# A change to a kernel

A Trainium2 kernel in Tile. Each change is traced through the code before it is run; then its result is given, and at the end why.

## The reference

~~~python
import jax, jax.numpy as jnp
from jax import lax
import numpy as np
D_MODEL = 1024
BATCH = 1
SEQ = 256
DEPTH = 1
POOL_WIDTH = D_MODEL // 2
POOL_WINDOWS = (2, 4, 8, 16)
N_POOL_GROUPS = len(POOL_WINDOWS)
POOL_GROUP = POOL_WIDTH // N_POOL_GROUPS
N_HEADS = 8
HEAD_DIM = 64
ATTN_WIDTH = N_HEADS * HEAD_DIM
MOBA_BLOCK = 256
MOBA_TOPK = 3
Q_CHUNK = 32
D_FF = 4 * D_MODEL
N_BRANCHES = 2
IN_WIDTH = POOL_WIDTH + 3 * ATTN_WIDTH + N_BRANCHES * D_MODEL
EPS = 1e-6
NEG = -1e30
kernel_name = "hybrid_pool_moba_gated_block"
def rmsnorm(x, g):
    xf = x.astype(jnp.float32)
    y = xf * lax.rsqrt(jnp.mean(xf * xf, axis=-1, keepdims=True) + EPS) * g.astype(jnp.float32)
    return y.astype(x.dtype)
def alibi_slopes(n_heads):
    return jnp.asarray(2.0 ** (-8.0 * np.arange(1, n_heads + 1) / n_heads), dtype=jnp.float32)
def pool_mixer(p, pool_w, pool_scale):
    pf = p.astype(jnp.float32)
    B, S, _ = pf.shape
    cs = jnp.concatenate([jnp.zeros_like(pf[:, :1]), jnp.cumsum(pf, axis=1)], axis=1)
    t = jnp.arange(S)
    outs = []
    for g, w in enumerate(POOL_WINDOWS):
        sl = slice(g * POOL_GROUP, (g + 1) * POOL_GROUP)
        lo = jnp.maximum(t + 1 - w, 0)
        win_sum = cs[:, 1:, sl] - cs[:, lo, sl]
        count = jnp.minimum(t + 1, w).astype(jnp.float32)[None, :, None]
        outs.append(win_sum / count - pf[:, :, sl])
    y = jnp.stack(outs, axis=2)
    y = jnp.einsum('bsgc,gcd->bsgd', y, pool_w.astype(jnp.float32))
    y = y.reshape(B, S, POOL_WIDTH) * pool_scale.astype(jnp.float32)
    return y.astype(p.dtype)
def moba_attention(q, k, v):
    B, S, H, Dh = q.shape
    nb = -(-S // MOBA_BLOCK)
    s_pad = nb * MOBA_BLOCK
    qf = q.transpose(0, 2, 1, 3).astype(jnp.float32) * (HEAD_DIM ** -0.5)
    pad = ((0, 0), (0, 0), (0, s_pad - S), (0, 0))
    kf = jnp.pad(k.transpose(0, 2, 1, 3).astype(jnp.float32), pad)
    vf = jnp.pad(v.transpose(0, 2, 1, 3).astype(jnp.float32), pad)
    kb = kf.reshape(B, H, nb, MOBA_BLOCK, Dh)
    vb = vf.reshape(B, H, nb, MOBA_BLOCK, Dh)
    slope = alibi_slopes(H)[None, :, None, None]
    t = jnp.arange(S)
    qblk = t // MOBA_BLOCK
    k_sel = min(MOBA_TOPK, nb - 1)
    if k_sel > 0:
        kmean = jnp.mean(kb, axis=3)
        gate = jnp.einsum('bhsd,bhnd->bhsn', qf, kmean)
        past = jnp.arange(nb)[None, :] < qblk[:, None]
        gate = jnp.where(past[None, None], gate, NEG)
        _, sel = lax.top_k(gate, k_sel)
    else:
        sel = jnp.zeros((B, H, S, 0), dtype=jnp.int32)
    n_chunks = S // Q_CHUNK
    q_c = qf.reshape(B, H, n_chunks, Q_CHUNK, Dh).transpose(2, 0, 1, 3, 4)
    sel_c = sel.reshape(B, H, n_chunks, Q_CHUNK, k_sel).transpose(2, 0, 1, 3, 4)
    bi = jnp.arange(B)[:, None, None]
    hi = jnp.arange(H)[None, :, None]
    kpos_in = jnp.arange(MOBA_BLOCK)
    def chunk_attn(args):
        c, qc, selc = args
        tq = c * Q_CHUNK + jnp.arange(Q_CHUNK)
        own = (c * Q_CHUNK) // MOBA_BLOCK
        k_own = lax.dynamic_slice_in_dim(kf, own * MOBA_BLOCK, MOBA_BLOCK, axis=2)
        v_own = lax.dynamic_slice_in_dim(vf, own * MOBA_BLOCK, MOBA_BLOCK, axis=2)
        ks = own * MOBA_BLOCK + kpos_in
        dist = (tq[:, None] - ks[None, :]).astype(jnp.float32)
        s_own = jnp.einsum('bhqd,bhkd->bhqk', qc, k_own) - slope * dist[None, None]
        s_own = jnp.where((ks[None, :] <= tq[:, None])[None, None], s_own, NEG)
        scores = [s_own]
        idxs = []
        for j in range(k_sel):
            idx = selc[..., j]
            kg = kb[bi, hi, idx]
            kpos = idx[..., None] * MOBA_BLOCK + kpos_in
            d = (tq[None, None, :, None] - kpos).astype(jnp.float32)
            s = jnp.einsum('bhqd,bhqkd->bhqk', qc, kg) - slope * d
            s = jnp.where((idx < own)[..., None], s, NEG)
            scores.append(s)
            idxs.append(idx)
        p = jax.nn.softmax(jnp.concatenate(scores, axis=-1), axis=-1)
        out = jnp.einsum('bhqk,bhkd->bhqd', p[..., :MOBA_BLOCK], v_own)
        for j, idx in enumerate(idxs):
            vg = vb[bi, hi, idx]
            pj = p[..., (j + 1) * MOBA_BLOCK:(j + 2) * MOBA_BLOCK]
            out = out + jnp.einsum('bhqk,bhqkd->bhqd', pj, vg)
        return out
    out = lax.map(chunk_attn, (jnp.arange(n_chunks), q_c, sel_c))
    out = out.transpose(1, 0, 3, 2, 4).reshape(B, S, H * Dh)
    return out.astype(q.dtype)
def setup_inputs(seed: int = 0) -> dict:
    key = jax.random.key(seed)
    ks = jax.random.split(key, 16)
    f32 = jnp.float32
    def nrm(k, shape, fan_in):
        return jax.random.normal(k, shape, f32) * (fan_in ** -0.5)
    def gain(k, shape):
        return 1.0 + 0.02 * jax.random.normal(k, shape, f32)
    L = DEPTH
    return {
        "x": jax.random.normal(ks[0], (BATCH, SEQ, D_MODEL), f32),
        "norm_mix_pre": gain(ks[1], (L, D_MODEL)),
        "w_in": nrm(ks[2], (L, D_MODEL, IN_WIDTH), D_MODEL),
        "b_gate": 0.01 * jax.random.normal(ks[3], (L, N_BRANCHES * D_MODEL), f32),
        "pool_w": nrm(ks[4], (L, N_POOL_GROUPS, POOL_GROUP, POOL_GROUP), POOL_GROUP),
        "pool_scale": gain(ks[5], (L, POOL_WIDTH)),
        "w_branch_pool": nrm(ks[6], (L, POOL_WIDTH, D_MODEL), POOL_WIDTH),
        "w_branch_attn": nrm(ks[7], (L, ATTN_WIDTH, D_MODEL), ATTN_WIDTH),
        "w_out": nrm(ks[8], (L, D_MODEL, D_MODEL), D_MODEL),
        "norm_mix_post": gain(ks[9], (L, D_MODEL)),
        "norm_mlp_pre": gain(ks[10], (L, D_MODEL)),
        "w_up": nrm(ks[11], (L, D_MODEL, D_FF), D_MODEL),
        "w_down": nrm(ks[12], (L, D_FF, D_MODEL), D_FF),
        "norm_mlp_post": gain(ks[13], (L, D_MODEL)),
    }
def reference(x, norm_mix_pre, w_in, b_gate, pool_w, pool_scale, w_branch_pool, w_branch_attn, w_out,
              norm_mix_post, norm_mlp_pre, w_up, w_down, norm_mlp_post):
    B, S, _ = x.shape
    h = x
    o_q = POOL_WIDTH
    o_k = o_q + ATTN_WIDTH
    o_v = o_k + ATTN_WIDTH
    o_g = o_v + ATTN_WIDTH
    for l in range(DEPTH):
        u = rmsnorm(h, norm_mix_pre[l])
        z = u @ w_in[l]
        p = z[..., :o_q]
        q = z[..., o_q:o_k].reshape(B, S, N_HEADS, HEAD_DIM)
        k = z[..., o_k:o_v].reshape(B, S, N_HEADS, HEAD_DIM)
        v = z[..., o_v:o_g].reshape(B, S, N_HEADS, HEAD_DIM)
        g = z[..., o_g:] + b_gate[l]
        g_pool, g_attn = g[..., :D_MODEL], g[..., D_MODEL:]
        y_pool = pool_mixer(p, pool_w[l], pool_scale[l]) @ w_branch_pool[l]
        y_attn = moba_attention(q, k, v) @ w_branch_attn[l]
        m = jax.nn.sigmoid(g_pool) * y_pool + jax.nn.sigmoid(g_attn) * y_attn
        h = h + rmsnorm(m @ w_out[l], norm_mix_post[l])
        u2 = rmsnorm(h, norm_mlp_pre[l])
        a = jnp.square(jax.nn.relu(u2 @ w_up[l]))
        h = h + rmsnorm(a @ w_down[l], norm_mlp_post[l])
    return h
_drawn_inputs = setup_inputs
def setup_inputs(seed=0):
    import zlib
    import numpy as np
    out = dict(_drawn_inputs(seed))
    spreads = {}
    factors = {'norm_mix_pre': 3.095,
     'b_gate': 23.742,
     'pool_scale': 10.784,
     'norm_mix_post': 10.387,
     'norm_mlp_pre': 44.023,
     'norm_mlp_post': 54.194}
    for name, (base, spread) in spreads.items():
        noise = np.random.default_rng([zlib.crc32(name.encode()), seed]).standard_normal(out[name].shape)
        drawn = base * np.exp(spread * noise) if base else spread * noise
        out[name] = __import__('jax').numpy.asarray(drawn.astype(out[name].dtype))
    for name, factor in factors.items():
        out[name] = (out[name] * factor).astype(out[name].dtype)
    return out
~~~

## The kernel

This version passes the check below.

~~~python
from contextlib import ExitStack
import concourse.bass as bass
import concourse.tile as tile
from concourse import mybir
from concourse.masks import make_identity
from concourse._compat import with_exitstack
F32 = mybir.dt.float32
F32R = mybir.dt.float32r
BF16 = mybir.dt.bfloat16
AF = mybir.ActivationFunctionType
ALU = mybir.AluOpType
AX = mybir.AxisListType
ENG = mybir.EngineType
P = 128
D = 1024
S = 256
NT = S // P
KD = D // P
H = 8
DH = 64
PW = 512
AW = 512
NG = 4
DFF = 4096
EPS = 1e-6
QSCALE = DH ** -0.5
MASKED = -1e33
@with_exitstack
def hybrid_block(ctx: ExitStack, tc: tile.TileContext, x, norm_mix_pre, w_in, b_gate, pool_w, pool_scale,
                 w_branch_pool, w_branch_attn, w_out, norm_mix_post, norm_mlp_pre, w_up, w_down,
                 norm_mlp_post, out):
    nc = tc.nc
    ctx.enter_context(tc.manual_schedule(engines={ENG.PE, ENG.Activation, ENG.DVE, ENG.SP, ENG.Pool}))
    const = ctx.enter_context(tc.tile_pool(name="const", bufs=1))
    act = ctx.enter_context(tc.tile_pool(name="act", bufs=1))
    wraw = ctx.enter_context(tc.tile_pool(name="wraw", bufs=3))
    wspl = ctx.enter_context(tc.tile_pool(name="wspl", bufs=4))
    junk = ctx.enter_context(tc.tile_pool(name="junk", bufs=1))
    small = ctx.enter_context(tc.tile_pool(name="small", bufs=2))
    psum = ctx.enter_context(tc.tile_pool(name="psum", bufs=8, space=bass.MemoryType.PSUM))
    def bank(name):
        return psum.tile([P, 512], F32, tag="bank", name=name)
    mix = ExitStack()
    mixer = mix.enter_context(tc.tile_pool(name="mixer", bufs=1))
    fill = nc.const_aps.tensor(1.0, [P, P], BF16)
    busy = bank("busy")
    def keep_busy(n):
        for _ in range(n):
            nc.tensor.matmul(busy[:, 0:P], fill, fill, start=True, stop=True)
    keep_busy(26)
    eps = const.tile([P, 1], F32, name="eps")
    nc.vector.memset(eps, EPS)
    warm = const.tile([P, 1], F32, name="warm")
    nc.scalar.activation(warm, eps, AF.Sqrt)
    ident = const.tile([P, P], F32, name="ident")
    make_identity(nc, ident)
    class Block:
        def __init__(self, w, k0, nk, c0, n, name, by=None):
            self.w, self.k0, self.nk, self.c0, self.n, self.name, self.by = w, k0, nk, c0, n, name, by or nk
        def load(self, k=0):
            if k == 0:
                self.raw = wraw.tile([P, self.nk, self.n], F32, tag="raw", name=self.name + "_r")
            r0 = (self.k0 + k) * P
            nc.sync.dma_start(self.raw[:, k:k + self.by, :], self.w[
                r0:r0 + self.by * P, self.c0:self.c0 + self.n].rearrange("(k p) c -> p k c", p=P))
        def allot(self):
            self.hi = wspl.tile([P, self.nk, self.n], F32R, tag="hi", name=self.name + "_h")
            self.lo = wspl.tile([P, self.nk, self.n], F32R, tag="lo", name=self.name + "_l")
        def split_hi(self, k=0, eng=None):
            s = slice(k, k + self.by)
            if eng:
                eng.tensor_copy(self.hi[:, s, :], self.raw[:, s, :])
            else:
                nc.scalar.activation(self.hi[:, s, :], self.raw[:, s, :], AF.Copy)
        def split_lo(self, eng, k=0, c=slice(None)):
            s = slice(k, k + self.by)
            eng.tensor_tensor(self.lo[:, s, c], self.raw[:, s, c], self.hi[:, s, c].bitcast(F32), ALU.subtract)
        def split(self, shared):
            self.allot()
            for k in range(0, self.nk, self.by):
                self.split_piece(k, shared)
        def split_piece(self, k, shared, hi=None):
            cut = self.n * 11 // 16
            self.split_hi(k, hi)
            if shared:
                self.split_lo(nc.vector, k, slice(0, cut))
                self.split_lo(nc.gpsimd, k, slice(cut, self.n))
            else:
                self.split_lo(nc.vector, k)
        def load_all(self):
            for k in range(0, self.nk, self.by):
                self.load(k)
    NCH = DFF // 512
    order = []
    def group(w, c0, n, rows, name, by=None):
        nk = 2048 // n
        g = [Block(w, k0, nk, c0, n, f"{name}_{k0}", by) for k0 in range(rows.start, rows.stop, nk)]
        order.extend(g)
        return g
    all_k = range(0, KD)
    bv = [Block(w_in[0], k0, 4, PW + 2 * AW, 512, f"v_{k0}", by=1) for k0 in (0, 4)]
    bq = group(w_in[0], PW, 512, all_k, "q", by=2)
    bk = group(w_in[0], PW + AW, 512, all_k, "k")
    bp = group(w_in[0], 0, 512, all_k, "p")
    bg = [group(w_in[0], PW + 3 * AW + 512 * i, 512, all_k, f"g{i}") for i in range(4)]
    bb = [group(w[0], c * 512, 512, range(0, 4), f"b{n}{c}")
          for c in range(2) for n, w in (("p", w_branch_pool), ("a", w_branch_attn))]
    bo = group(w_out[0], 0, D, all_k, "o")
    bu, bd = [None] * NCH, [None] * NCH
    for j in (0, 1):
        bu[j] = group(w_up[0], j * 512, 512, all_k, f"up{j}")
    for j in range(NCH):
        bd[j] = group(w_down[0], 0, D, range(4 * j, 4 * j + 4), f"dn{j}")
        if j + 2 < NCH:
            bu[j + 2] = group(w_up[0], (j + 2) * 512, 512, all_k, f"up{j + 2}")
    done = [0, 0]
    shared = [b for g in bb + bg[0:3] + [bq, bp, bo, bu[0], bu[1]] for b in g]
    def load_next():
        if done[0] < len(order):
            order[done[0]].load_all()
            done[0] += 1
    def next_block():
        done[1] += 1
        return order[done[1] - 1]
    def split_next(n=1):
        for _ in range(n):
            if done[1] < len(order):
                b = next_block()
                b.split(b in shared)
                load_next()
    x_sb = act.tile([P, NT, D], F32, name="x_sb")
    def load_x(t, n):
        c = slice(n * 512, (n + 1) * 512)
        nc.sync.dma_start(x_sb[:, t, c], x[0, t * P:(t + 1) * P, c])
    class Columns:
        def __init__(self, name, parts, tag):
            self.name, self.parts = name, parts
            self.n = sum(n for _, n in parts)
            self.row = mixer.tile([self.n, P], F32, tag=tag, name=name + "_row")
            self.col = const.tile([P, self.n], F32, name=name + "_col")
        def load(self):
            at = 0
            for src, n in self.parts:
                nc.sync.dma_start(self.row[at:at + n, :], src[0].rearrange("(k p) -> k p", p=P))
                at += n
        def turn(self):
            ps = bank(self.name + "_ps")
            nc.tensor.transpose(ps[:, 0:self.n], self.row, ident[0:self.n, 0:self.n])
            nc.vector.tensor_copy(self.col, ps[:, 0:self.n])
        def __getitem__(self, k):
            return self.col[:, k:k + 1]
    g_mix = Columns("g_mix", [(norm_mix_pre, KD)], "oTh")
    others = Columns("others", [(norm_mlp_pre, KD), (pool_scale, NG), (b_gate, 16)], "oTl")
    G_MLP, P_SCALE, B_GATE = 0, KD, KD + NG
    load_x(0, 0)
    load_x(0, 1)
    g_mix.load()
    crossed = [0, 4, 1, 5, 2, 6, 3, 7]
    for k in crossed:
        bv[k // 4].load(k % 4)
    load_x(1, 0)
    load_x(1, 1)
    load_next()
    others.load()
    dist = const.tile([P, 384], F32, name="dist")
    nc.gpsimd.iota(dist[:, 0:256], pattern=[[1, 256]], base=-P, channel_multiplier=-1,
                   allow_small_or_imprecise_dtypes=True)
    nc.gpsimd.iota(dist[:, 256:384], pattern=[[1, P]], base=0, channel_multiplier=-1,
                   allow_small_or_imprecise_dtypes=True)
    nc.gpsimd.affine_select(out=dist[:, 0:256], in_=dist[:, 0:256], compare_op=ALU.is_ge, fill=MASKED,
                            base=P, pattern=[[-1, 256]], channel_multiplier=1)
    nc.gpsimd.affine_select(out=dist[:, 256:384], in_=dist[:, 256:384], compare_op=ALU.is_ge, fill=MASKED,
                            base=0, pattern=[[-1, P]], channel_multiplier=1)
    def mm3(ps, whl, rhl, start, stop):
        (wh, wl), (rh, rl) = whl, rhl
        nc.tensor.matmul(ps, wh, rh, start=start, stop=False, skip_group_check=True)
        nc.tensor.matmul(ps, wh, rl, start=False, stop=False, skip_group_check=True)
        nc.tensor.matmul(ps, wl, rh, start=False, stop=stop, skip_group_check=True)
    def mm3_wide(pss, xhl, whl, start, stop):
        (xh, xl), (wh, wl) = xhl, whl
        for n, ps in enumerate(pss):
            c = slice(n * 512, (n + 1) * 512)
            nc.tensor.matmul(ps, xh, wh[:, c], start=start, stop=False, skip_group_check=True)
            nc.tensor.matmul(ps, xh, wl[:, c], start=False, stop=False, skip_group_check=True)
        for n, ps in enumerate(pss):
            c = slice(n * 512, (n + 1) * 512)
            nc.tensor.matmul(ps, xl, wh[:, c], start=False, stop=stop, skip_group_check=True)
    def tokens(hl, k, t):
        c = slice(t * P, (t + 1) * P)
        return hl[0][:, k, c], hl[1][:, k, c]
    def wide(blocks, k):
        b = blocks[k // 2]
        return b.hi[:, k % 2, :], b.lo[:, k % 2, :]
    def narrow(blocks, k, c=slice(0, 512)):
        b = blocks[k // 4]
        return b.hi[:, k % 4, c], b.lo[:, k % 4, c]
    def two(ps):
        return ps.rearrange("p (n s) -> p n s", n=2)
    def halves():
        return [(n, slice(n * 512, (n + 1) * 512)) for n in range(2)]
    def sumsq_act(src, ss, scale=1.0):
        o = junk.tile([P, 512], BF16, name="scr_a")[:, 0:src.shape[1]]
        nc.scalar.activation(o, src, AF.Square, scale=scale, accum_out=ss)
    def sumsq_dve(src, ss):
        o = junk.tile([P, 512], BF16, name="scr_v")[:, 0:src.shape[1]]
        nc.vector.scalar_tensor_tensor(o, src, 1.0, src, op0=ALU.mult, op1=ALU.mult, accum_out=ss)
    def sumsq(src, ss):
        sumsq_act(src[:, 0:512], ss[:, 0:1])
        sumsq_act(src[:, 512:768], ss[:, 1:2])
        sumsq_dve(src[:, 768:D], ss[:, 2:3])
    def rstd(ss, rr):
        m = small.tile([P, 1], F32, name="m")
        nc.vector.tensor_scalar(m, ss[:, 0:1], ss[:, 1:2], ss[:, 2:3], op0=ALU.add, op1=ALU.add)
        yield
        sq = small.tile([P, 1], F32, name="sq")
        nc.scalar.activation(sq, m, AF.Sqrt, bias=eps, scale=1.0 / D)
        v = small.tile([P, 1], F32, name="v")
        nc.vector.tensor_scalar(v, m, -0.5 / D, -0.5 * EPS, op0=ALU.mult, op1=ALU.add)
        yield
        r = small.tile([P, 1], F32, name="r")
        nc.vector.reciprocal(r, sq)
        a = small.tile([P, 1], F32, name="nwt")
        nc.vector.scalar_tensor_tensor(a, r, r, v, op0=ALU.mult, op1=ALU.mult)
        nc.vector.scalar_tensor_tensor(rr, a, 1.5, r, op0=ALU.add, op1=ALU.mult)
        yield
    def run(chain):
        for _ in chain:
            pass
    def turn(src, k4, name):
        ps = bank(name)
        for j in range(4):
            nc.tensor.transpose(ps[:, j * P:(j + 1) * P], src[:, (4 * k4 + j) * P:(4 * k4 + j + 1) * P], ident)
        return ps
    def scaled_parts(hl, k, t, ps, gain):
        c = slice(t * P, (t + 1) * P)
        v = ps[:, (k % 4) * P:(k % 4 + 1) * P]
        hi, lo = hl[0][:, k, c], hl[1][:, k, c]
        nc.scalar.activation(hi, v, AF.Copy, scale=gain)
        nc.vector.scalar_tensor_tensor(lo, v, gain, hi.bitcast(F32), op0=ALU.mult, op1=ALU.subtract)
    def turned_parts(hl, t, ps, g):
        for k in crossed:
            scaled_parts(hl, k, t, ps[k // 4], g(k))
    def parts(hi, lo, v):
        nc.scalar.activation(hi, v, AF.Copy)
        nc.vector.tensor_tensor(lo, v, hi.bitcast(F32), ALU.subtract)
    v_sb = mixer.tile([P, NT, AW], F32, name="v_sb")
    xs = act.tile([P, NT, D], F32, tag="xs", name="xs")
    u = tuple(act.tile([P, KD, S], F32R, tag=f"uT_{i}", name=f"u{i}") for i in "hl")
    v_sb = mixer.tile([P, NT, AW], F32, name="v_sb")
    u = tuple(act.tile([P, KD, S], F32R, tag=f"uT_{i}", name=f"u{i}") for i in "hl")
    rr = [const.tile([P, 1], F32, name=f"rr{t}") for t in range(NT)]
    def norm_x(t):
        ss = small.tile([P, 3], F32, name="ss")
        sumsq(x_sb[:, t, :], ss)
        yield
        yield from rstd(ss, rr[t])
    def turn_x(t):
        return [turn(x_sb[:, t, :], k4, f"x_ps{t}{k4}") for k4 in range(2)]
    def u_parts(k, t, ps):
        scaled_parts(u, k, t, ps[k // 4], g_mix[k])
    vps = [bank(f"v_ps{t}") for t in range(NT)]
    def v_rows(t, k, first, last):
        mm3(vps[t], tokens(u, k, t), narrow(bv, k), first, last)
    V, G = nc.vector, nc.gpsimd
    for b in bv:
        b.allot()
    xT = [turn(x_sb[:, 0, :], 0, "x_ps00")]
    g_mix.turn()
    xT.append(turn(x_sb[:, 0, :], 1, "x_ps01"))
    keep_busy(14)
    x1T = []
    for i, k in enumerate(crossed):
        u_parts(k, 0, xT)
        bv[k // 4].split_piece(k % 4, True)
        if i == 4:
            load_next()
        if i == KD - 1:
            x1T.append(turn(x_sb[:, 1, :], 0, "x_ps10"))
        v_rows(0, k, i == 0, i == KD - 1)
    load_next()
    x1T.append(turn(x_sb[:, 1, :], 1, "x_ps11"))
    for i, k in enumerate(crossed):
        u_parts(k, 1, x1T)
        v_rows(1, k, i == 0, i == KD - 1)
        if i == 3:
            for b in bq:
                b.allot()
            bq[0].split_piece(0, True)
    done[1] += 2
    bq[0].split_piece(2, True, nc.vector)
    bq[1].split_piece(0, True)
    bq[1].split_piece(2, True, nc.vector)
    load_next()
    load_next()
    others.turn()
    pw = const.tile([P, NG, P], F32, name="pw")
    nc.sync.dma_start(pw, pool_w[0].rearrange("g c d -> c g d"))
    spread = mixer.tile([P, S], F32, tag="pt0", name="spread")
    rrow = const.tile([P, S], F32, name="rrow")
    def norms_x():
        chains = [norm_x(t) for t in range(NT)]
        for c in chains:
            next(c)
        bk[0].allot()
        bk[0].split_hi()
        for _ in range(3):
            for c in chains:
                next(c)
        for t in range(NT):
            nc.vector.tensor_scalar(spread[:, t * P:(t + 1) * P], ident, 0.0, rr[t], op0=ALU.mult, op1=ALU.add)
        bk[0].split_lo(nc.vector)
        done[1] += 1
        load_next()
    def evac_v():
        for t in range(NT):
            nc.scalar.activation(v_sb[:, t, :], vps[t], AF.Copy, scale=rr[t])
    def turn_factors():
        rps = bank("rr_ps")
        for t in range(NT):
            nc.tensor.transpose(rps[:, t * P:(t + 1) * P], spread[:, t * P:(t + 1) * P], ident)
        nc.vector.tensor_copy(rrow, rps[:, 0:S])
    def by_token(dst, ps):
        nc.vector.tensor_tensor(dst, two(ps), rrow[:, None, :].to_broadcast([P, 2, S]), ALU.mult)
    prob = mixer.tile([P, H, 384], F32, tag="prob", name="prob")
    def fill_slopes(heads, eng):
        for h in heads:
            eng.tensor_scalar(prob[:, h, :], dist, 2.0 ** (-8.0 * (h + 1) / H), None, op0=ALU.mult)
    def features(blocks, f2, evac, name, ahead=2, early=None):
        ps = bank(f"{name}_ps{f2}")
        for j in range(2):
            c = slice((2 * f2 + j) * P, (2 * f2 + j + 1) * P)
            for k in range(KD):
                mm3(ps[:, j * S:(j + 1) * S], narrow(blocks, k, c), (u[0][:, k, :], u[1][:, k, :]), k == 0, k == KD - 1)
        if early:
            early(2 * f2, ps)
        if f2 == 0:
            split_next(ahead)
        if evac:
            evac(2 * f2, ps)
        return ps
    stacked = mixer.tile([P, 2 * H, S], F32R, tag="sg", name="stacked")
    q2, k2 = stacked[:, 0:H, :], stacked[:, H:2 * H, :]
    ql = mixer.tile([P, 4, S], F32R, tag="q_yh", name="ql")
    own = [slice(i * DH, (i + 1) * DH) for i in range(2)]
    def evac_q(f, ps):
        v = two(ps)
        for i in range(2):
            hs = slice(2 * f + i, 2 * f + i + 3, 2)
            r, other = own[i], own[1 - i]
            nc.scalar.activation(q2[r, hs, :], v[r], AF.Copy, scale=QSCALE)
            nc.gpsimd.dma_start(q2[other, hs, :], q2[r, hs, :])
            nc.vector.scalar_tensor_tensor(ql[r, f:f + 2, :], v[r], QSCALE, q2[r, hs, :].bitcast(F32),
                                           op0=ALU.mult, op1=ALU.subtract)
    def evac_k(f, ps):
        v = mixer.tile([P, 2, S], F32, tag=("pt1", "k_yl")[f // 2], name=f"k{f}")
        by_token(v, ps)
        for i in range(2):
            hs = slice(2 * f + i, 2 * f + i + 3, 2)
            r, other = own[i], own[1 - i]
            nc.scalar.activation(k2[r, hs, :], v[r], AF.Copy)
            nc.vector.tensor_tensor(k2[other, hs, :], v[r], k2[r, hs, :].bitcast(F32), ALU.subtract)
    norms_x()
    fill_slopes(range(4), nc.gpsimd)
    features(bq, 0, evac_q, "q", 1)
    evac_v()
    features(bq, 1, evac_q, "q")
    turn_factors()
    fill_slopes(range(4, H), nc.gpsimd)
    features(bk, 0, None, "k", early=evac_k)
    k_ps1 = features(bk, 1, None, "k")
    nmax = mixer.tile([P, H, 2], F32, name="nmax")
    ssum = mixer.tile([P, 2, H], F32, name="ssum")
    rsum = mixer.tile([P, 2, H], F32, name="rsum")
    spans = ((1, 0, 256), (0, 256, 384))
    def scores(hp):
        pss = [bank(f"s_ps{2 * hp + i}") for i in range(2)]
        for i in range(2):
            h, r = 2 * hp + i, own[i]
            for t in (1, 0):
                c, o = slice(t * P, (t + 1) * P), pss[i][:, (1 - t) * S:(2 - t) * S]
                nc.tensor.matmul(o, q2[:, h, c], k2[:, h, :], start=True, stop=False, skip_group_check=True)
                nc.tensor.matmul(o, ql[r, hp, c], k2[r, h, :], start=False, stop=True, skip_group_check=True)
        for i in range(2):
            h = 2 * hp + i
            for t, a, b in spans:
                nc.vector.scalar_tensor_tensor(prob[:, h, a:b], pss[i][:, a:b], rr[t], prob[:, h, a:b],
                                               op0=ALU.mult, op1=ALU.add)
        hs = slice(2 * hp, 2 * hp + 2)
        for t, a, b in spans:
            nc.vector.tensor_reduce(nmax[:, hs, t], prob[:, hs, a:b], axis=AX.X, op=ALU.max, negate=True)
        for h in range(2 * hp, 2 * hp + 2):
            for t, a, b in spans:
                nc.scalar.activation(prob[:, h, a:b], prob[:, h, a:b], AF.Exp, bias=nmax[:, h, t:t + 1],
                                     accum_out=ssum[:, t, h:h + 1])
    pTs = {}
    def turn_probs(hp):
        for h in range(2 * hp, 2 * hp + 2):
            pp = bank(f"t_ps{h}")
            nc.tensor.transpose(pp[:, 0:P], prob[:, h, 256:384], ident)
            nc.tensor.transpose(pp[:, P:2 * P], prob[:, h, 0:P], ident)
            nc.tensor.transpose(pp[:, 2 * P:3 * P], prob[:, h, P:2 * P], ident)
            pTs[h] = mixer.tile([P, 384], F32, tag="pT", name=f"pT{h}", bufs=4)
            nc.scalar.activation(pTs[h], pp[:, 0:384], AF.Copy)
    def attend(po, hp):
        for h in range(2 * hp, 2 * hp + 2):
            c = slice(h * DH, (h + 1) * DH)
            nc.tensor.matmul(po[0][:, c], pTs[h][:, 0:P], v_sb[:, 0, c], start=True, stop=True, skip_group_check=True)
            nc.tensor.matmul(po[1][:, c], pTs[h][:, P:2 * P], v_sb[:, 0, c], start=True, stop=False,
                             skip_group_check=True)
            nc.tensor.matmul(po[1][:, c], pTs[h][:, 2 * P:3 * P], v_sb[:, 1, c], start=False, stop=True,
                             skip_group_check=True)
    o_sb = mixer.tile([P, NT, AW], F32, name="o_sb")
    oT = tuple(mixer.tile([P, 4, S], F32R, tag=f"oT{i}", name=f"oT{i}") for i in "hl")
    def attended(po):
        nc.vector.reciprocal(rsum, ssum)
        for t in range(NT):
            nc.vector.tensor_tensor(o_sb[:, t, :].rearrange("p (h d) -> p h d", h=H),
                                    po[t].rearrange("p (h d) -> p h d", h=H),
                                    rsum[:, t, :, None].to_broadcast([P, H, DH]), ALU.mult)
    def turn_attended():
        for t in range(NT):
            c = slice(t * P, (t + 1) * P)
            ps = turn(o_sb[:, t, :], 0, f"ot_ps{t}")
            parts(oT[0][:, :, c], oT[1][:, :, c], ps.rearrange("p (f s) -> p f s", f=4))
    PAD = 16
    pt = [mixer.tile([P, NG, PAD + S], F32, tag=f"pt{i}", name=f"pt{i}") for i in range(3)]
    for i in range(3):
        nc.gpsimd.memset(pt[i][:, :, 0:PAD], 0.0)
    rc = const.tile([P, NG, PAD], F32, name="rc")
    nc.gpsimd.iota(rc, pattern=[[0, NG], [1, PAD]], base=1, channel_multiplier=0, allow_small_or_imprecise_dtypes=True)
    for g in range(NG):
        nc.gpsimd.tensor_scalar(rc[:, g, :], rc[:, g, :], float(2 << g), None, op0=ALU.min)
    def evac_p(f, ps):
        by_token(pt[0][:, f:f + 2, PAD:], ps)
    yT = []
    def pool(g):
        src, dst, sh = pt[0 if g == 0 else 1 + (g + 1) % 2], pt[1 + g % 2], 1 << g
        nc.vector.tensor_tensor(dst[:, g:, PAD:], src[:, g:, PAD:], src[:, g:, PAD - sh:PAD + S - sh], ALU.add)
        y = dst[:, g, :]
        nc.vector.tensor_tensor(y[:, PAD:2 * PAD], y[:, PAD:2 * PAD], rc[:, g, :], ALU.mult)
        nc.vector.tensor_tensor(y[:, PAD:2 * PAD], y[:, PAD:2 * PAD], pt[0][:, g, PAD:2 * PAD], ALU.subtract)
        nc.vector.scalar_tensor_tensor(y[:, 2 * PAD:], y[:, 2 * PAD:], 1.0 / (2 << g), pt[0][:, g, 2 * PAD:],
                                       op0=ALU.mult, op1=ALU.subtract)
        yT.append(y[:, PAD:])
    yp = []
    def split_pool():
        parts(pws[0], pws[1], pw)
        for g in range(NG):
            nc.scalar.activation(ys[0][:, g, :], yT[g], AF.Copy)
            nc.gpsimd.tensor_tensor(ys[1][:, g, :], yT[g], ys[0][:, g, :].bitcast(F32), ALU.subtract)
    def pool_project(g2):
        if not yp:
            yp.extend(mixer.tile([P, NG, S], F32R, tag=t, name=t[2:]) for t in ("q_yh", "k_yl"))
        ps = bank(f"y_ps{g2}")
        for j in range(2):
            g = 2 * g2 + j
            mm3(ps[:, j * S:(j + 1) * S], (pws[0][:, g, :], pws[1][:, g, :]), (ys[0][:, g, :], ys[1][:, g, :]),
                True, True)
        for j in range(2):
            g = 2 * g2 + j
            v, sc = ps[:, j * S:(j + 1) * S], others[P_SCALE + g]
            nc.scalar.activation(yp[0][:, g, :], v, AF.Copy, scale=sc)
            nc.vector.scalar_tensor_tensor(yp[1][:, g, :], v, sc, yp[0][:, g, :].bitcast(F32),
                                           op0=ALU.mult, op1=ALU.subtract)
    def gates(i, f2):
        def evac(f, ps):
            c = 4 * i + f
            for j in range(2):
                nc.scalar.activation(sg[:, c + j, :], sg[:, c + j, :], AF.Sigmoid, bias=others[B_GATE + c + j])
        def early(f, ps):
            by_token(sg[:, 4 * i + f:4 * i + f + 2, :], ps)
        features(bg[i], f2, evac, f"g{i}", early=early)
    nc.scalar.activation(warm, eps, AF.Exp)
    scores(0)
    scores(1)
    evac_k(2, k_ps1)
    features(bp, 0, evac_p, "p")
    po = [bank(f"o_ps{t}") for t in range(NT)]
    turn_probs(0)
    features(bp, 1, evac_p, "p")
    turn_probs(1)
    scores(2)
    scores(3)
    sg = mixer.tile([P, 16, S], F32, tag="sg", name="sg")
    nc.vector.reciprocal(rc, rc)
    pool(0)
    pool(1)
    gates(0, 0)
    attend(po, 0)
    attend(po, 1)
    gates(0, 1)
    pool(2)
    pool(3)
    turn_probs(2)
    turn_probs(3)
    gates(1, 0)
    attend(po, 2)
    attend(po, 3)
    attended(po)
    ys_pws = mixer.tile([P, 2, NG, S + P], F32R, tag="prob", name="ys_pws")
    ys = [ys_pws[:, i, :, 0:S] for i in range(2)]
    pws = [ys_pws[:, i, :, S:S + P] for i in range(2)]
    gates(1, 1)
    turn_attended()
    split_pool()
    gates(2, 0)
    pool_project(0)
    gates(2, 1)
    pool_project(1)
    def broadcast(src, name):
        t = const.tile([P, D], F32, name=name)
        nc.sync.dma_start(t, bass.AP(tensor=src.tensor, offset=src.offset, ap=[[0, P], [1, D]]))
        return t
    g_mix_post = broadcast(norm_mix_post[0], "g_mix_post")
    g_mlp_post = broadcast(norm_mlp_post[0], "g_mlp_post")
    gates(3, 0)
    gates(3, 1)
    nc.scalar.activation(warm, eps, AF.Sqrt)
    m = tuple(act.tile([P, KD, S], F32R, tag=f"uT_{i}", name=f"m{i}") for i in "hl")
    for c in range(2):
        for f2 in range(2):
            f = 4 * c + 2 * f2
            pp, pa = bank(f"bp_ps{f}"), bank(f"ba_ps{f}")
            sp, sa = sg[:, f:f + 2, :], sg[:, 8 + f:10 + f, :]
            for ps, w, y, g in ((pp, bb[2 * c], yp, sp), (pa, bb[2 * c + 1], oT, sa)):
                for j in range(2):
                    cs = slice((2 * f2 + j) * P, (2 * f2 + j + 1) * P)
                    for k in range(4):
                        mm3(ps[:, j * S:(j + 1) * S], narrow(w, k, cs), (y[0][:, k, :], y[1][:, k, :]), k == 0, k == 3)
                nc.vector.tensor_tensor(g, two(ps), g, ALU.mult)
                if ps is pp and (c, f2) == (1, 1):
                    split_next()
            nc.gpsimd.tensor_tensor(sp, sp, sa, ALU.add)
            if c == 0 or f2 == 1:
                split_next()
            parts(m[0][:, f:f + 2, :], m[1][:, f:f + 2, :], sp)
            if c == 0:
                split_next()
    mix.close()
    work = ctx.enter_context(tc.tile_pool(name="work", bufs=2))
    h_sb = work.tile([P, NT, D], F32, name="h_sb", bufs=1)
    u2 = tuple(work.tile([P, KD, S], F32R, name=f"u2{i}", bufs=1) for i in "hl")
    def gained(dst, ps, g, c):
        nc.vector.tensor_tensor(dst[:, c], ps, g[:, c], ALU.mult)
    def out_proj(t, ks, pss, n=None):
        for k in ks:
            if n is None:
                mm3_wide(pss, tokens(m, k, t), wide(bo, k), k == 0, k == KD - 1)
            else:
                h, l = wide(bo, k)
                c = slice(n * 512, (n + 1) * 512)
                mm3(pss[n], tokens(m, k, t), (h[:, c], l[:, c]), k == 0, k == KD - 1)
    def resid(t, pss, meanwhile=None):
        h = h_sb[:, t, :]
        ss = small.tile([P, 3], F32, name="ss")
        rr = small.tile([P, 1], F32, name="rr")
        nc.gpsimd.memset(ss[:, 2:3], 0.0)
        sumsq_act(pss[0], ss[:, 0:1])
        gained(h, pss[0], g_mix_post, slice(0, 512))
        sumsq_act(pss[1], ss[:, 1:2])
        chain = rstd(ss, rr)
        next(chain)
        next(chain)
        gained(h, pss[1], g_mix_post, slice(512, D))
        if meanwhile:
            meanwhile()
        run(chain)
        for n, c in halves():
            nc.vector.scalar_tensor_tensor(h[:, c], h[:, c], rr, x_sb[:, t, c], op0=ALU.mult, op1=ALU.add)
    def split_on_pool():
        b = next_block()
        b.allot()
        b.split_hi()
        b.split_lo(nc.gpsimd)
        load_next()
    r2 = [const.tile([P, 1], F32, name=f"r2_{t}") for t in range(NT)]
    def row_factor(t):
        ss = small.tile([P, 3], F32, name="ss")
        rr = small.tile([P, 1], F32, name="rr")
        sumsq(h_sb[:, t, :], ss)
        run(rstd(ss, rr))
        nc.vector.tensor_tensor(r2[t], rr, rr, ALU.mult)
    def up_parts(j):
        return tuple(work.tile([P, 4, S], F32R, tag=f"a{i}", name=f"a{i}{j}") for i in "hl")
    def squared_relu(ps, name):
        r = work.tile([P, 512], F32, tag="relu", name="relu" + name)
        nc.scalar.activation(r, ps, AF.Relu)
        a = work.tile([P, 512], F32, tag="a", name="a" + name)
        nc.vector.tensor_tensor(a, ps, r, ALU.mult)
        return a
    a0 = up_parts(0)
    def up_tokens(t, ks, ps):
        for k in ks:
            mm3(ps, tokens(u2, k, t), narrow(bu[0], k), k == 0, k == 7)
    def up_turned(t, a):
        ps = turn(a, 0, f"ut_ps{t}")
        c = slice(t * P, (t + 1) * P)
        parts(a0[0][:, :, c], a0[1][:, :, c], ps.rearrange("p (f s) -> p f s", f=4))
    def up_half(j, f2, a):
        ps = bank(f"up_ps{j}_{f2}")
        for i in range(2):
            cs = slice((2 * f2 + i) * P, (2 * f2 + i + 1) * P)
            for k in range(KD):
                mm3(ps[:, i * S:(i + 1) * S], narrow(bu[j], k, cs), (u2[0][:, k, :], u2[1][:, k, :]),
                    k == 0, k == KD - 1)
        if f2 == 0:
            split_next(2)
        q = two(squared_relu(ps, f"{j}_{f2}"))
        parts(a[0][:, 2 * f2:2 * f2 + 2, :], a[1][:, 2 * f2:2 * f2 + 2, :], q)
    po = [[bank(f"wo_ps{t}{n}") for n in range(2)] for t in range(NT)]
    def g_mlp(k):
        return others[G_MLP + k]
    out_proj(0, range(KD), po[0])
    resid(0, po[0])
    out_proj(1, range(4), po[1])
    split_next()
    split_on_pool()
    hT = [turn(h_sb[:, 0, :], k4, f"h_ps0{k4}") for k4 in range(2)]
    turned_parts(u2, 0, hT, g_mlp)
    out_proj(1, range(4, KD - 2), po[1])
    for n in range(2):
        out_proj(1, range(KD - 2, KD), po[1], n)
    resid(1, po[1], split_on_pool)
    p0 = bank("up_ps0_0")
    up_tokens(0, range(KD - 2), p0)
    hT = [turn(h_sb[:, 1, :], 0, "h_ps10")]
    up_tokens(0, range(KD - 2, KD - 1), p0)
    hT.append(turn(h_sb[:, 1, :], 1, "h_ps11"))
    up_tokens(0, range(KD - 1, KD), p0)
    turned_parts(u2, 1, hT, g_mlp)
    at = squared_relu(p0, "0_0")
    p1 = bank("up_ps0_1")
    up_tokens(1, crossed, p1)
    split_next()
    up_turned(0, at)
    row_factor(0)
    at = squared_relu(p1, "0_1")
    a1 = up_parts(1)
    up_half(1, 0, a1)
    up_turned(1, at)
    row_factor(1)
    up_half(1, 1, a1)
    pd = [[bank(f"d_ps{t}{n}") for n in range(2)] for t in range(NT)]
    o_out = work.tile([P, NT, D], F32, name="o_out", bufs=1)
    def finish(t):
        o = o_out[:, t, :]
        ss = small.tile([P, 3], F32, name="ss")
        rr = small.tile([P, 1], F32, name="rr")
        def gain(a, b):
            nc.vector.scalar_tensor_tensor(o[:, a:b], pd[t][a // 512][:, a % 512:a % 512 + b - a], r2[t],
                                           g_mlp_post[:, a:b], op0=ALU.mult, op1=ALU.mult)
        nc.gpsimd.memset(ss[:, 2:3], 0.0)
        sumsq_act(pd[t][0], ss[:, 0:1], r2[t])
        gain(0, 512)
        sumsq_act(pd[t][1], ss[:, 1:2], r2[t])
        chain = rstd(ss, rr)
        next(chain)
        next(chain)
        gain(512, 768)
        nc.scalar.activation(o[:, 768:D], pd[t][1][:, 256:512], AF.Copy, scale=r2[t])
        nc.gpsimd.tensor_tensor(o[:, 768:D], o[:, 768:D], g_mlp_post[:, 768:D], ALU.mult)
        run(chain)
        for a, b in ((0, 384), (384, 768), (768, D)):
            nc.vector.scalar_tensor_tensor(o[:, a:b], o[:, a:b], rr, h_sb[:, t, a:b], op0=ALU.mult, op1=ALU.add)
            nc.sync.dma_start(out[0, t * P:(t + 1) * P, a:b], o[:, a:b])
    prev, nxt = a0, a1
    for j in range(NCH):
        last = j == NCH - 1
        for t, k in [(t, k) for t in range(NT) for k in range(4)]:
            if last and t == NT - 1:
                continue
            mm3_wide(pd[t], tokens(prev, k, t), wide(bd[j], k), j == 0 and k == 0, last and k == 3)
        split_next(2)
        if last:
            break
        if j + 2 < NCH:
            a = up_parts(j + 2)
            up_half(j + 2, 0, a)
            up_half(j + 2, 1, a)
        else:
            a = None
        prev, nxt = nxt, a
    finish(0)
    for n, c in halves():
        for k in range(4):
            h, l = wide(bd[-1], k)
            mm3(pd[1][n], tokens(prev, k, 1), (h[:, c], l[:, c]), False, k == 3)
    finish(1)
_INS = ["x", "norm_mix_pre", "w_in", "b_gate", "pool_w", "pool_scale", "w_branch_pool", "w_branch_attn", "w_out",
        "norm_mix_post", "norm_mlp_pre", "w_up", "w_down", "norm_mlp_post"]
_OUTS = [((1, S, D), "float32")]
def kernel(**inputs):
    import numpy as _np
    import concourse.bacc as _bacc
    import concourse.tile as _tile
    from concourse import mybir as _mybir
    from concourse.bass_utils import run_bass_kernel_spmd as _run
    nc = _bacc.Bacc("TRN2", target_bir_lowering=False, num_devices=1)
    arrays, args = {}, []
    for name in _INS:
        a = _np.ascontiguousarray(inputs[name])
        arrays[f"in_{name}_dram"] = a
        args.append(nc.dram_tensor(f"in_{name}_dram", a.shape, _mybir.dt.from_np(a.dtype), kind="ExternalInput").ap())
    for i, (shape, dtype) in enumerate(_OUTS):
        dt = _mybir.dt.from_np(_np.dtype(dtype))
        args.append(nc.dram_tensor(f"out_{i}_dram", shape, dt, kind="ExternalOutput").ap())
    with _tile.TileContext(nc) as tc:
        hybrid_block(tc, *args)
    r = _run(nc, [arrays], core_ids=[0])
    got = tuple(r.results[0][f"out_{i}_dram"] for i in range(len(_OUTS)))
    return got[0]
~~~

## The check

Each version is built for the chip and then run in the instruction-level simulator with its race detector on. The run must end, and the outputs must be finite and agree with the reference within bounds. A version can fail by a data race, a semaphore race, a deadlock, NaN or inf, wrong values, a read of memory that it has not written, or a refusal by the build. The simulator fills memory that was never written with NaN and refuses most reads of bytes that still belong to an earlier tile. Tile gives a tile its slot at its first write; tiles of one tag take their slots in the order in which the code first writes them, while other ready work may be reordered; a deadlock over slots is found when the kernel is built. The race detector takes semaphore waits and drains, with what follows from them, as order. Queue order serves between TensorE's matmuls and transposes, except in the row-tile case below; on another engine it does not order a compute instruction's write after an earlier compute instruction's read, whatever the distance. It also counts as data races, when nothing orders them, two engines on one PSUM bank and 32-partition quadrant, reads included; two matmuls from different row tiles of one tiling mode into one bank and quadrant; and two Pool instructions in which different Q7 cores both read or both write the same 16 partitions, the cores being counted from each operand's start partition. A wait on an engine's compute instruction covers its earlier compute instructions. Most reads of SBUF or PSUM bytes last written under another tensor's name are refused, padding included.

## Change 1, to the kernel above

~~~diff
--- before.py
+++ after.py
@@ -156,10 +156,11 @@
     load_x(0, 1)
     g_mix.load()
     crossed = [0, 4, 1, 5, 2, 6, 3, 7]
-    for k in crossed:
+    for i, k in enumerate(crossed):
         bv[k // 4].load(k % 4)
-    load_x(1, 0)
-    load_x(1, 1)
+        if i == 1:
+            load_x(1, 0)
+            load_x(1, 1)
     load_next()
     others.load()
     dist = const.tile([P, 384], F32, name="dist")
@@ -264,32 +265,33 @@
     V, G = nc.vector, nc.gpsimd
     for b in bv:
         b.allot()
-    xT = [turn(x_sb[:, 0, :], 0, "x_ps00")]
+    xT = [[turn(x_sb[:, 0, :], 0, "x_ps00")]]
     g_mix.turn()
-    xT.append(turn(x_sb[:, 0, :], 1, "x_ps01"))
+    xT[0].append(turn(x_sb[:, 0, :], 1, "x_ps01"))
     keep_busy(14)
-    x1T = []
     for i, k in enumerate(crossed):
-        u_parts(k, 0, xT)
+        u_parts(k, 0, xT[0])
         bv[k // 4].split_piece(k % 4, True)
-        if i == 4:
+        if i >= 2:
+            before = crossed[i - 2]
+            u_parts(before, 1, xT[1])
+            v_rows(1, before, i == 2, False)
+        v_rows(0, k, i == 0, i == KD - 1)
+        if i == 1:
+            xT.append([turn(x_sb[:, 1, :], n, f"x_ps1{n}") for n in range(2)])
+        if i == 6:
             load_next()
-        if i == KD - 1:
-            x1T.append(turn(x_sb[:, 1, :], 0, "x_ps10"))
-        v_rows(0, k, i == 0, i == KD - 1)
     load_next()
-    x1T.append(turn(x_sb[:, 1, :], 1, "x_ps11"))
-    for i, k in enumerate(crossed):
-        u_parts(k, 1, x1T)
-        v_rows(1, k, i == 0, i == KD - 1)
-        if i == 3:
-            for b in bq:
-                b.allot()
-            bq[0].split_piece(0, True)
+    for b in bq:
+        b.allot()
+    bq[0].split_piece(0, True)
+    for k in crossed[-2:]:
+        u_parts(k, 1, xT[1])
+        v_rows(1, k, False, k == 7)
     done[1] += 2
-    bq[0].split_piece(2, True, nc.vector)
+    bq[0].split_piece(2, True)
     bq[1].split_piece(0, True)
-    bq[1].split_piece(2, True, nc.vector)
+    bq[1].split_piece(2, True)
     load_next()
     load_next()
     others.turn()
@@ -325,12 +327,14 @@
     def fill_slopes(heads, eng):
         for h in heads:
             eng.tensor_scalar(prob[:, h, :], dist, 2.0 ** (-8.0 * (h + 1) / H), None, op0=ALU.mult)
+    def feature(ps, j, blocks, f, k):
+        mm3(ps[:, j * S:(j + 1) * S], narrow(blocks, k, slice(f * P, (f + 1) * P)), (u[0][:, k, :], u[1][:, k, :]),
+            k == 0, k == KD - 1)
     def features(blocks, f2, evac, name, ahead=2, early=None):
         ps = bank(f"{name}_ps{f2}")
         for j in range(2):
-            c = slice((2 * f2 + j) * P, (2 * f2 + j + 1) * P)
             for k in range(KD):
-                mm3(ps[:, j * S:(j + 1) * S], narrow(blocks, k, c), (u[0][:, k, :], u[1][:, k, :]), k == 0, k == KD - 1)
+                feature(ps, j, blocks, 2 * f2 + j, k)
         if early:
             early(2 * f2, ps)
         if f2 == 0:
@@ -361,9 +365,16 @@
             nc.vector.tensor_tensor(k2[other, hs, :], v[r], k2[r, hs, :].bitcast(F32), ALU.subtract)
     norms_x()
     fill_slopes(range(4), nc.gpsimd)
-    features(bq, 0, evac_q, "q", 1)
+    qps = [bank(f"q_ps{f2}") for f2 in range(2)]
+    for k in range(KD):
+        for f2 in range(2):
+            feature(qps[f2], 0, bq, 2 * f2, k)
+    split_next()
     evac_v()
-    features(bq, 1, evac_q, "q")
+    for f2 in range(2):
+        for k in range(KD):
+            feature(qps[f2], 1, bq, 2 * f2 + 1, k)
+        evac_q(2 * f2, qps[f2])
     turn_factors()
     fill_slopes(range(4, H), nc.gpsimd)
     features(bk, 0, None, "k", early=evac_k)
~~~

### Trace

1. The diff, hunk by hunk.
 - Loads: `load_x(1, 0)` and `load_x(1, 1)` move from after the eight `bv` loads to after the second. Touches SP order, `x_sb[:, 1, :]` and the `raw` tag.
 - V phase: `xT` becomes a list of lists and `x1T` goes. Token tile 1 runs two pieces behind tile 0. Touches tag `bank`, `u`, `v_ps1`, the place of one `load_next()`, and the place and hi engine of the `bq` splits.
 - `feature`: one column group's `mm3` call is factored out of `features`.
 - Q phase: `features(bq, 0/1, ...)` becomes two banks `q_ps0` and `q_ps1`, filled k by k for j = 0, then j = 1 with `evac_q` after each bank.

2. Do the loads still create `raw` before a later piece writes it? `crossed` is 0, 4, 1, 5, 2, 6, 3, 7. At i = 0, `bv[0].load(0)` makes the tile; at i = 1, `bv[1].load(0)` makes the second. Loads of 1, 5, ... write into these. The two x loads follow i = 1 once each and write columns 0:512 and 512:1024 of tile 1. `bq[0]` then takes the third of the three `raw` slots. None of these transfers needs a release, so SP cannot stall on a slot here.

3. Is `xT[1]` there when it is first read? At i = 1 the append runs after `v_rows(0, 4, ...)`. Its first reader is at i = 2, `u_parts(before, 1, xT[1])`. `u_parts` indexes `ps[k // 4]`, so both lists need two entries. `xT[0]` receives its second before the loop, and `xT[1]` is built with two. No remaining line names `x1T`.

4. Pieces of tile 1 by hand. i = 2: before = 0, start True. i = 3: 4. i = 4: 1. i = 5: 5. i = 6: 2. i = 7: 6. After the loop: 3 with stop False, then 7 with stop True. All eight k appear once, and only the first starts. The weights of `before` were written by `split_piece` two trips earlier; those of 3 and 7 at i = 6 and 7. `u[...][:, before, 128:256]` is written by `u_parts(before, 1, ...)` directly ahead of the matmuls that read it.

5. Can `v_rows(0, ...)` interleaved with `v_rows(1, ...)` clear a partial sum? The Trainium skill (PSUM page) says a starting matmul clears the written bits of its whole bank on the touched quadrants. The two groups use `vps[0]` and `vps[1]`, separate tiles each padded to a bank, so the start at i = 2 leaves `v_ps0` alone.

6. Does the earlier opening of `x_ps10` and `x_ps11` exhaust the eight banks? First writes in order: busy, x_ps00, g_mix_ps, x_ps01, v_ps0, x_ps10, x_ps11, v_ps1. That is exactly eight, even with nothing released. The ninth, `others_ps`, needs a release. `busy` is last written by `keep_busy(14)` and `g_mix_ps` was copied out before the loop, so it waits on nothing later in the PE queue.

7. Do ACT and DVE meet in one x bank? `scaled_parts` reads `v` on both, and the DVE instruction needs `hi` from ACT. The next ACT read of the same bank may follow a DVE read. All four banks are ordinary PSUM tiles, and same-bank pairs of two engines are serialized by the dependency tracking. The PE transposes into x_ps10 and x_ps11 precede their readers by a data dependency. Closed.

8. Raw slots. Block order is bq0, bq1, bk0, bk1, bp0. The first `load_next()` loads bq0. The one at i = 6 loads bq1 into the slot of `bv[0].raw`; piece 3, its last reader, was split in that same trip. The one after the loop loads bk0 into the slot of `bv[1].raw`, whose last piece 7 was split at i = 7. The two after the `bq` splits load bk1 and bp0 into the slots of bq0 and bq1, all four pieces of which have been split. Five calls, as before: initial, i = 6, after the loop, and two more.

9. `hi` and `lo` slots: four each. bv0, bv1, bq0 and bq1 fill them. The first `bq` piece is written before the last two `v_rows`; does that demand a release held by them? No, bq0 and bq1 take slots three and four. The fifth, `bk[0]`, is first written in `norms_x`, waiting on the reads of `bv[0]` at k = 3, already queued on PE. Those reads wait on `u_parts` ahead on ACT and DVE. No cycle forms.

10. Are the `bq` splits complete? With `by=2`, calls at 0 and 2 cover planes 0:2 and 2:4 of both blocks. Dropping `nc.vector` sends the copy to ACT through `AF.Copy` into F32R, the form used elsewhere. The low parts split at cut 352 between DVE and Pool, covering 0:352 and 352:512. All operands are SBUF, so Pool can access them.

11. `feature` arithmetic: `f = 2 * f2 + j` gives `slice(f * P, (f + 1) * P)`, equal to the removed `c`. The other callers compute the same products.

12. Q phase. First loop, k = 0: q_ps0 columns 0:256 with feature 0, q_ps1 columns 0:256 with feature 2, both starting. k = 3 and k = 7 add in the same places, with stop at 7. Second part, f2 = 0: columns 256:512 with feature 1, starting at k = 0. Does this start destroy columns 0:256? It clears bits, not data, and no matmul adds to those columns again. The same holds for f2 = 1 with feature 3. Each bank is complete before its `evac_q(2 * f2, ...)`.

13. Does `evac_q` get all its inputs? `v = two(ps)` takes both halves: f = 0 writes heads 0, 2 and 1, 3; f = 2 writes heads 4, 6 and 5, 7. `ql[r, f:f + 2, :]` matches. While ACT and DVE empty q_ps0, PE writes q_ps1, another bank.

14. Counters after the change. `norms_x` takes `done[1]` from 2 to 3. The single `split_next()` takes bk1, placed in bv1's hi and lo slots; their last readers are queued before. The removed `features(bq, 0, ..., 1)` called it once, and the f2 = 1 call did not call it. Later `features(bk, 0, ...)` splits bp0 and bp1 into the slots of bq0 and bq1, whose last readers precede it on PE.

15. Could two open q banks close a cycle? Live at that point: v_ps0, v_ps1, q_ps0, q_ps1. `evac_v` is queued on ACT before `evac_q` and needs only `vps` and `rr`, both ready without q. `rr_ps` then makes at most five, and `k_ps0` six; no PE write waits for a release behind it. From `scores(0)` onward, allocations stand as before.

16. Weighing. No group lost its start, no tile is read before its write, and no slot wait closes on itself. The riskiest new access is the second start in `q_ps0` and `q_ps1` after the k-interleaved first half. It closes on the bits-only clearing and on `feature(qps[f2], 1, ...)` writing disjoint columns. The early x_ps10 and x_ps11 banks come next, closed by the count of eight. The forecast is that the version passes.

Verdict before the run: it passes the check (chance of passing: 94 in 100).

### Result

The version passed the check.

## Why change 1 passed

A near version gave wrong values:

~~~text
output 0 (1, 256, 1024): relative error 3.764e-02 (under 2e-2 is asked for); farthest at (0, 33, 768): -38.41789627075195 for -56.03711700439453
~~~

From that version to this one:

~~~diff
--- before.py
+++ after.py
@@ -328,12 +328,12 @@
         for h in heads:
             eng.tensor_scalar(prob[:, h, :], dist, 2.0 ** (-8.0 * (h + 1) / H), None, op0=ALU.mult)
-    def features(blocks, f2, evac, name, ahead=2, early=None, crossing=False):
+    def feature(ps, j, blocks, f, k):
+        mm3(ps[:, j * S:(j + 1) * S], narrow(blocks, k, slice(f * P, (f + 1) * P)), (u[0][:, k, :], u[1][:, k, :]),
+            k == 0, k == KD - 1)
+    def features(blocks, f2, evac, name, ahead=2, early=None):
         ps = bank(f"{name}_ps{f2}")
-        steps = [(j, k) for j in range(2) for k in range(KD)]
-        if crossing:
-            steps.sort(key=lambda s: s[1])
-        for j, k in steps:
-            c = slice((2 * f2 + j) * P, (2 * f2 + j + 1) * P)
-            mm3(ps[:, j * S:(j + 1) * S], narrow(blocks, k, c), (u[0][:, k, :], u[1][:, k, :]), k == 0, k == KD - 1)
+        for j in range(2):
+            for k in range(KD):
+                feature(ps, j, blocks, 2 * f2 + j, k)
         if early:
             early(2 * f2, ps)
@@ -366,7 +366,14 @@
     norms_x()
     fill_slopes(range(4), nc.gpsimd)
-    features(bq, 0, evac_q, "q", 1, crossing=True)
+    qps = [bank(f"q_ps{f2}") for f2 in range(2)]
+    for k in range(KD):
+        for f2 in range(2):
+            feature(qps[f2], 0, bq, 2 * f2, k)
+    split_next()
     evac_v()
-    features(bq, 1, evac_q, "q")
+    for f2 in range(2):
+        for k in range(KD):
+            feature(qps[f2], 1, bq, 2 * f2 + 1, k)
+        evac_q(2 * f2, qps[f2])
     turn_factors()
     fill_slopes(range(4, H), nc.gpsimd)
~~~

The place most easily broken is the new k-outer order of the q products. A starting matmul clears the written bits of its whole 2 KiB bank on the quadrants it writes (the Trainium skill, PSUM page), so two unfinished groups must not both start in one bank and quadrant.

In this version `feature(qps[f2], 0, bq, 2 * f2, k)` puts the two interleaved groups in different banks. Group j = 1 starts in each bank only after j = 0 has added k = 7. That start clears bits, not data, and nothing adds to columns 0:256 again.

The near version sorted the steps by k inside one bank: (0,0), (1,0), (0,1), (1,1), and so on. The start of (1,0) cleared the bits of columns 0:256. The first product of (0,1) then overwrote them, so all three products of k = 0 were lost for feature 0, the q rows of heads 0 and 1. Each later k was added normally.

One of eight contraction blocks missing from two heads' queries gives finite wrong output, as the message shows: relative error 3.764e-02 where under 2e-2 is asked. The message names no instruction; the link to these lines rests on the short diff and the bit rule.

The trace in hindsight. Step 12 decided it, with step 5 stating the rule: the second start in `q_ps0` and `q_ps1` comes after the first group is complete and writes disjoint columns. Recounted: eight first writes of banks up to `v_ps1`, five `load_next()` calls, the cut at 352, `done[1]` from 2 to 3. The pass settles the bank count of step 6, the raw and split slots of steps 8 and 9, and the cycle doubt of step 15 for build and simulator; a chip run is not run.

To carry over. When a matmul loop is reordered so that the contraction index is outermost, list each start and each later add per PSUM bank: no group may start in a bank and quadrant where another group still has adds to come.
